# Prefetch of the last expert's final down-projection weight pairs in the MoE phase, with the semaphore counts that go with it

A Trainium2 kernel in raw Bass, reviewed for correctness before it was run.

## The reference

~~~python
import jax, jax.numpy as jnp
from jax import lax
import numpy as np
D_MODEL = 1024
BATCH = 1
SEQ = 256
DEPTH = 2
LRU_WIDTH = 512
LRU_BLOCKS = 8
LRU_BLOCK = LRU_WIDTH // LRU_BLOCKS
LRU_C = 8.0
CONV_WIDTH = 4
RWKV_HEADS = 8
RWKV_HEAD = 64
RWKV_WIDTH = RWKV_HEADS * RWKV_HEAD
W_LORA = 64
A_LORA = 64
G_LORA = 128
LN_X_EPS = 1e-5 * RWKV_HEAD
MLSTM_HEADS = 8
MLSTM_HEAD = 128
MLSTM_WIDTH = MLSTM_HEADS * MLSTM_HEAD
MLSTM_CHUNK = 128
D_FF = 2816
N_EXPERTS = 8
TOP_K = 2
EXPERT_BLOCK = 256
RMS_EPS = 1e-6
EVEN_IN = 2 * LRU_WIDTH + 3 * RWKV_WIDTH + W_LORA + A_LORA + G_LORA
ODD_IN = 2 * MLSTM_WIDTH + 2 * MLSTM_HEADS
kernel_name = 'hybrid_rglru_rwkv7_mlstm_moe'
def rms_norm(x, w):
    x32 = x.astype(jnp.float32)
    y = x32 * lax.rsqrt(jnp.mean(x32 * x32, axis=-1, keepdims=True) + RMS_EPS)
    return y.astype(x.dtype) * w
def causal_dwconv(x, w, b):
    y = lax.conv_general_dilated(
        x, w[:, None, :].astype(x.dtype), window_strides=(1,),
        padding=[(w.shape[0] - 1, 0)],
        dimension_numbers=('NWC', 'WIO', 'NWC'),
        feature_group_count=x.shape[-1])
    return y + b
def token_shift(x):
    return jnp.pad(x, ((0, 0), (1, 0), (0, 0)))[:, :-1]
def swiglu(x, w1, w3, w2):
    return (jax.nn.silu(x @ w1) * (x @ w3)) @ w2
def linear_recurrence(a, b):
    def combine(l, r):
        return l[0] * r[0], r[0] * l[1] + r[1]
    return lax.associative_scan(combine, (a, b), axis=1)[1]
def rg_lru(xc, gate_a_w, gate_a_b, gate_x_w, gate_x_b, lam):
    B, S, _ = xc.shape
    xb = xc.reshape(B, S, LRU_BLOCKS, LRU_BLOCK)
    r = jax.nn.sigmoid(jnp.einsum('bsgi,gij->bsgj', xb, gate_a_w).reshape(B, S, LRU_WIDTH) + gate_a_b)
    i = jax.nn.sigmoid(jnp.einsum('bsgi,gij->bsgj', xb, gate_x_w).reshape(B, S, LRU_WIDTH) + gate_x_b)
    log_a = -LRU_C * r * jax.nn.softplus(-lam)
    is_first = (jnp.arange(S) == 0)[None, :, None]
    mult = jnp.where(is_first, 1.0, jnp.sqrt(-jnp.expm1(2.0 * log_a)))
    return linear_recurrence(jnp.exp(log_a), mult * i * xc)
def rwkv7_scan(r, w, k, v, kk, a):
    B, S, H, N = r.shape
    def step(state, inp):
        r_t, w_t, k_t, v_t, kk_t, a_t = inp
        sa = jnp.einsum('bhvk,bhk->bhv', state, -kk_t)
        state = (state * w_t[:, :, None, :]
                 + sa[..., None] * (kk_t * a_t)[:, :, None, :]
                 + v_t[..., None] * k_t[:, :, None, :])
        return state, jnp.einsum('bhvk,bhk->bhv', state, r_t)
    xs = tuple(jnp.moveaxis(t, 1, 0) for t in (r, w, k, v, kk, a))
    _, y = lax.scan(step, jnp.zeros((B, H, N, N), jnp.float32), xs)
    return jnp.moveaxis(y, 0, 1)
def rwkv7_mix(p_rw, shift_mu, w0, w_up, a0, a_up, g_up, k_k, k_a, r_k, ln_x_w, ln_x_b):
    B, S, _ = p_rw.shape
    p = p_rw.astype(jnp.float32)
    p = p + shift_mu * (token_shift(p) - p)
    cuts = [RWKV_WIDTH, 2 * RWKV_WIDTH, 3 * RWKV_WIDTH, 3 * RWKV_WIDTH + W_LORA,
            3 * RWKV_WIDTH + W_LORA + A_LORA]
    r, k, v, xw, xa, xg = jnp.split(p, cuts, axis=-1)
    w_log = -jax.nn.softplus(-(w0 + jnp.tanh(xw) @ w_up)) - 0.5
    decay = jnp.exp(-jnp.exp(w_log))
    a = jax.nn.sigmoid(a0 + xa @ a_up)
    g = jax.nn.sigmoid(xg) @ g_up
    def heads(t):
        return t.reshape(B, S, RWKV_HEADS, RWKV_HEAD)
    kk = heads(k * k_k)
    kk = kk / jnp.maximum(jnp.sqrt(jnp.sum(kk * kk, axis=-1, keepdims=True)), 1e-12)
    r, k, v, decay, a = heads(r), heads(k), heads(v), heads(decay), heads(a)
    k = k * (1.0 + (a - 1.0) * k_a.reshape(RWKV_HEADS, RWKV_HEAD))
    y = rwkv7_scan(r, decay, k, v, kk, a)
    mu = jnp.mean(y, axis=-1, keepdims=True)
    var = jnp.mean(jnp.square(y - mu), axis=-1, keepdims=True)
    y = ((y - mu) * lax.rsqrt(var + LN_X_EPS)).reshape(B, S, RWKV_WIDTH) * ln_x_w + ln_x_b
    bonus = jnp.sum(r * k * r_k, axis=-1, keepdims=True) * v
    y = y + bonus.reshape(B, S, RWKV_WIDTH)
    return y * g
def mlstm_chunkwise(q, k, v, ig, logf):
    B, H, S, dk = q.shape
    dv = v.shape[-1]
    L = MLSTM_CHUNK
    nc = S // L
    q = q * (dk ** -0.5)
    def chunks(t):
        return jnp.moveaxis(t.reshape(t.shape[:2] + (nc, L) + t.shape[3:]), 2, 0)
    causal = jnp.tril(jnp.ones((L, L), dtype=bool))
    def step(carry, inp):
        C, n, m = carry
        qc, kc, vc, igc, lfc = inp
        b = jnp.cumsum(lfc, axis=-1)
        dlog = jnp.where(causal, b[..., :, None] - b[..., None, :] + igc[..., None, :], -jnp.inf)
        inter = b + m[..., None]
        m_t = jnp.maximum(inter, jnp.max(dlog, axis=-1))
        dmat = jnp.exp(dlog - m_t[..., None])
        s = jnp.einsum('bhtd,bhsd->bhts', qc, kc) * dmat
        sc = jnp.exp(inter - m_t)
        num = sc[..., None] * jnp.einsum('bhtd,bhde->bhte', qc, C) + jnp.einsum('bhts,bhse->bhte', s, vc)
        den = sc * jnp.einsum('bhtd,bhd->bht', qc, n) + jnp.sum(s, axis=-1)
        h = num / jnp.maximum(jnp.abs(den), jnp.exp(-m_t))[..., None]
        b_last = b[..., -1]
        wlog = b_last[..., None] - b + igc
        m_new = jnp.maximum(b_last + m, jnp.max(wlog, axis=-1))
        wts = jnp.exp(wlog - m_new[..., None])
        dec = jnp.exp(b_last + m - m_new)
        C = dec[..., None, None] * C + jnp.einsum('bhs,bhsd,bhse->bhde', wts, kc, vc)
        n = dec[..., None] * n + jnp.einsum('bhs,bhsd->bhd', wts, kc)
        return (C, n, m_new), h
    init = (jnp.zeros((B, H, dk, dv), jnp.float32), jnp.zeros((B, H, dk), jnp.float32),
            jnp.zeros((B, H), jnp.float32))
    _, h = lax.scan(step, init, (chunks(q), chunks(k), chunks(v), chunks(ig), chunks(logf)))
    return jnp.moveaxis(h, 0, 2).reshape(B, H, S, dv)
def moe_swiglu(xn, w_router, w1, w3, w2):
    B, S, D = xn.shape
    T = B * S
    M = T * TOP_K
    xt = xn.reshape(T, D)
    logits = (xt @ w_router).astype(jnp.float32)
    top_logit, top_idx = lax.top_k(logits, TOP_K)
    gates = jax.nn.softmax(top_logit, axis=-1)
    flat_e = top_idx.reshape(-1)
    flat_tok = jnp.repeat(jnp.arange(T, dtype=jnp.int32), TOP_K)
    order = jnp.argsort(flat_e)
    sorted_e = flat_e[order]
    sorted_tok = flat_tok[order]
    sorted_g = gates.reshape(-1)[order]
    counts = jnp.bincount(flat_e, length=N_EXPERTS)
    padded = ((counts + EXPERT_BLOCK - 1) // EXPERT_BLOCK) * EXPERT_BLOCK
    start = jnp.cumsum(counts) - counts
    pend = jnp.cumsum(padded)
    pstart = pend - padded
    dest = pstart[sorted_e] + (jnp.arange(M) - start[sorted_e])
    P = ((M + EXPERT_BLOCK - 1) // EXPERT_BLOCK + N_EXPERTS) * EXPERT_BLOCK
    nblk = P // EXPERT_BLOCK
    buf = jnp.zeros((P, D), xn.dtype).at[dest].set(xt[sorted_tok])
    blk_e = jnp.clip(jnp.searchsorted(pend, jnp.arange(nblk) * EXPERT_BLOCK, side='right'),
                     0, N_EXPERTS - 1)
    def expert_block(args):
        xb, e = args
        return swiglu(xb, w1[e], w3[e], w2[e])
    yb = lax.map(expert_block, (buf.reshape(nblk, EXPERT_BLOCK, D), blk_e))
    y_slot = yb.reshape(P, D)[dest] * sorted_g[:, None].astype(xn.dtype)
    out = jnp.zeros((T, D), xn.dtype).at[sorted_tok].add(y_slot)
    return out.reshape(B, S, D)
def even_layer(x, norm_mix, w_in, conv_w, conv_b, gate_a_w, gate_a_b, gate_x_w, gate_x_b,
               lam, shift_mu, w0, w_up, a0, a_up, g_up, k_k, k_a, r_k, ln_x_w, ln_x_b,
               w_out, norm_ffn, ffn_w1, ffn_w3, ffn_w2):
    xn = rms_norm(x, norm_mix)
    p = xn @ w_in
    lru_x = p[..., :LRU_WIDTH]
    lru_gate = p[..., LRU_WIDTH:2 * LRU_WIDTH]
    p_rw = p[..., 2 * LRU_WIDTH:]
    xc = causal_dwconv(lru_x, conv_w, conv_b).astype(jnp.float32)
    h = rg_lru(xc, gate_a_w, gate_a_b, gate_x_w, gate_x_b, lam)
    y_lru = h * jax.nn.gelu(lru_gate.astype(jnp.float32), approximate=True)
    y_rw = rwkv7_mix(p_rw, shift_mu, w0, w_up, a0, a_up, g_up, k_k, k_a, r_k, ln_x_w, ln_x_b)
    y = jnp.concatenate([y_lru, y_rw], axis=-1).astype(x.dtype)
    x = x + y @ w_out
    return x + swiglu(rms_norm(x, norm_ffn), ffn_w1, ffn_w3, ffn_w2)
def odd_layer(x, norm_mix, w_in, conv_w, conv_b, wq, wk, wv, ig_b, fg_b, mh_norm_w, w_out,
              norm_ffn, router, moe_w1, moe_w3, moe_w2):
    B, S, _ = x.shape
    xn = rms_norm(x, norm_mix)
    p = xn @ w_in
    x_m = p[..., :MLSTM_WIDTH]
    z = p[..., MLSTM_WIDTH:2 * MLSTM_WIDTH]
    ig_pre = p[..., 2 * MLSTM_WIDTH:2 * MLSTM_WIDTH + MLSTM_HEADS]
    fg_pre = p[..., 2 * MLSTM_WIDTH + MLSTM_HEADS:]
    xc = jax.nn.silu(causal_dwconv(x_m, conv_w, conv_b))
    xch = xc.reshape(B, S, MLSTM_HEADS, MLSTM_HEAD)
    q = jnp.einsum('bshi,hij->bhsj', xch, wq).astype(jnp.float32)
    k = jnp.einsum('bshi,hij->bhsj', xch, wk).astype(jnp.float32)
    v = jnp.einsum('bshi,hij->bhsj', x_m.reshape(B, S, MLSTM_HEADS, MLSTM_HEAD), wv).astype(jnp.float32)
    ig = jnp.moveaxis((ig_pre + ig_b).astype(jnp.float32), 2, 1)
    logf = jnp.moveaxis(jax.nn.log_sigmoid((fg_pre + fg_b).astype(jnp.float32)), 2, 1)
    h = jnp.moveaxis(mlstm_chunkwise(q, k, v, ig, logf), 1, 2)
    h = h * lax.rsqrt(jnp.mean(h * h, axis=-1, keepdims=True) + RMS_EPS)
    h = h.reshape(B, S, MLSTM_WIDTH) * mh_norm_w
    h = jax.nn.sigmoid(z.astype(jnp.float32)) * h
    x = x + h.astype(x.dtype) @ w_out
    return x + moe_swiglu(rms_norm(x, norm_ffn), router, moe_w1, moe_w3, moe_w2)
def setup_inputs(seed: int = 0) -> dict:
    key = jax.random.key(seed)
    ks = iter(jax.random.split(key, 64))
    D = D_MODEL
    def nrm(shape, scale):
        return scale * jax.random.normal(next(ks), shape, jnp.float32)
    def gain(n):
        return 1.0 + nrm((n,), 0.05)
    u = jax.random.uniform(next(ks), (LRU_WIDTH,), jnp.float32, 0.9, 0.999)
    base = u ** (1.0 / LRU_C)
    lam = jnp.log(base) - jnp.log1p(-base)
    return {
        'x': nrm((BATCH, SEQ, D), 1.0),
        'l0_norm_mix': gain(D),
        'l0_w_in': nrm((D, EVEN_IN), D ** -0.5),
        'l0_conv_w': nrm((CONV_WIDTH, LRU_WIDTH), CONV_WIDTH ** -0.5),
        'l0_conv_b': nrm((LRU_WIDTH,), 0.02),
        'l0_gate_a_w': nrm((LRU_BLOCKS, LRU_BLOCK, LRU_BLOCK), LRU_BLOCK ** -0.5),
        'l0_gate_a_b': nrm((LRU_WIDTH,), 0.1),
        'l0_gate_x_w': nrm((LRU_BLOCKS, LRU_BLOCK, LRU_BLOCK), LRU_BLOCK ** -0.5),
        'l0_gate_x_b': nrm((LRU_WIDTH,), 0.1),
        'l0_lru_lambda': lam,
        'l0_shift_mu': jax.random.uniform(next(ks), (EVEN_IN - 2 * LRU_WIDTH,), jnp.float32),
        'l0_w0': jnp.linspace(-6.0, 1.0, RWKV_WIDTH, dtype=jnp.float32) + nrm((RWKV_WIDTH,), 0.1),
        'l0_w_up': nrm((W_LORA, RWKV_WIDTH), 0.1),
        'l0_a0': nrm((RWKV_WIDTH,), 0.1),
        'l0_a_up': nrm((A_LORA, RWKV_WIDTH), 0.1),
        'l0_g_up': nrm((G_LORA, RWKV_WIDTH), G_LORA ** -0.5),
        'l0_k_k': 0.85 + nrm((RWKV_WIDTH,), 0.05),
        'l0_k_a': gain(RWKV_WIDTH),
        'l0_r_k': nrm((RWKV_HEADS, RWKV_HEAD), 0.1),
        'l0_ln_x_w': gain(RWKV_WIDTH),
        'l0_ln_x_b': nrm((RWKV_WIDTH,), 0.02),
        'l0_w_out': nrm((LRU_WIDTH + RWKV_WIDTH, D), (LRU_WIDTH + RWKV_WIDTH) ** -0.5),
        'l0_norm_ffn': gain(D),
        'l0_ffn_w1': nrm((D, D_FF), D ** -0.5),
        'l0_ffn_w3': nrm((D, D_FF), D ** -0.5),
        'l0_ffn_w2': nrm((D_FF, D), D_FF ** -0.5),
        'l1_norm_mix': gain(D),
        'l1_w_in': nrm((D, ODD_IN), D ** -0.5),
        'l1_conv_w': nrm((CONV_WIDTH, MLSTM_WIDTH), CONV_WIDTH ** -0.5),
        'l1_conv_b': nrm((MLSTM_WIDTH,), 0.02),
        'l1_wq': nrm((MLSTM_HEADS, MLSTM_HEAD, MLSTM_HEAD), MLSTM_HEAD ** -0.5),
        'l1_wk': nrm((MLSTM_HEADS, MLSTM_HEAD, MLSTM_HEAD), MLSTM_HEAD ** -0.5),
        'l1_wv': nrm((MLSTM_HEADS, MLSTM_HEAD, MLSTM_HEAD), MLSTM_HEAD ** -0.5),
        'l1_ig_b': nrm((MLSTM_HEADS,), 0.1),
        'l1_fg_b': jnp.linspace(3.0, 6.0, MLSTM_HEADS, dtype=jnp.float32) + nrm((MLSTM_HEADS,), 0.1),
        'l1_mh_norm_w': gain(MLSTM_WIDTH),
        'l1_w_out': nrm((MLSTM_WIDTH, D), MLSTM_WIDTH ** -0.5),
        'l1_norm_ffn': gain(D),
        'l1_router': nrm((D, N_EXPERTS), D ** -0.5),
        'l1_moe_w1': nrm((N_EXPERTS, D, D_FF), D ** -0.5),
        'l1_moe_w3': nrm((N_EXPERTS, D, D_FF), D ** -0.5),
        'l1_moe_w2': nrm((N_EXPERTS, D_FF, D), D_FF ** -0.5),
        'final_norm': gain(D),
    }
def reference(x, l0_norm_mix, l0_w_in, l0_conv_w, l0_conv_b, l0_gate_a_w, l0_gate_a_b,
              l0_gate_x_w, l0_gate_x_b, l0_lru_lambda, l0_shift_mu, l0_w0, l0_w_up, l0_a0,
              l0_a_up, l0_g_up, l0_k_k, l0_k_a, l0_r_k, l0_ln_x_w, l0_ln_x_b, l0_w_out,
              l0_norm_ffn, l0_ffn_w1, l0_ffn_w3, l0_ffn_w2,
              l1_norm_mix, l1_w_in, l1_conv_w, l1_conv_b, l1_wq, l1_wk, l1_wv, l1_ig_b,
              l1_fg_b, l1_mh_norm_w, l1_w_out, l1_norm_ffn, l1_router, l1_moe_w1,
              l1_moe_w3, l1_moe_w2, final_norm):
    layer_params = [
        (l0_norm_mix, l0_w_in, l0_conv_w, l0_conv_b, l0_gate_a_w, l0_gate_a_b, l0_gate_x_w,
         l0_gate_x_b, l0_lru_lambda, l0_shift_mu, l0_w0, l0_w_up, l0_a0, l0_a_up, l0_g_up,
         l0_k_k, l0_k_a, l0_r_k, l0_ln_x_w, l0_ln_x_b, l0_w_out, l0_norm_ffn, l0_ffn_w1,
         l0_ffn_w3, l0_ffn_w2),
        (l1_norm_mix, l1_w_in, l1_conv_w, l1_conv_b, l1_wq, l1_wk, l1_wv, l1_ig_b, l1_fg_b,
         l1_mh_norm_w, l1_w_out, l1_norm_ffn, l1_router, l1_moe_w1, l1_moe_w3, l1_moe_w2),
    ]
    for layer in range(DEPTH):
        if layer % 2 == 0:
            x = even_layer(x, *layer_params[layer])
        else:
            x = odd_layer(x, *layer_params[layer])
    return rms_norm(x, final_norm)
_drawn_inputs = setup_inputs
def setup_inputs(seed=0):
    import zlib
    import numpy as np
    out = dict(_drawn_inputs(seed))
    spreads = {}
    factors = {'l1_conv_b': 3.163, 'l1_ig_b': 64.0}
    for name, (base, spread) in spreads.items():
        noise = np.random.default_rng([zlib.crc32(name.encode()), seed]).standard_normal(out[name].shape)
        drawn = base * np.exp(spread * noise) if base else spread * noise
        out[name] = __import__('jax').numpy.asarray(drawn.astype(out[name].dtype))
    for name, factor in factors.items():
        out[name] = (out[name] * factor).astype(out[name].dtype)
    return out
~~~

## The kernel before

This version passed the check below.

Parts that the change does not touch are left out, as marked.

~~~python
from contextlib import ExitStack
import numpy as np
import concourse.bass as bass
from concourse import mybir
ALU = mybir.AluOpType
ACT = mybir.ActivationFunctionType
AX = mybir.AxisListType
F32 = mybir.dt.float32
I32 = mybir.dt.int32
U32 = mybir.dt.uint32
U8 = mybir.dt.uint8
P = 128
T = 256
D = 1024
KD = D // P
CH = T // P
F = 2816
NF = F // P
RS = NF // 2
NPAIR = NF // 2
ND = KD // 2
NPROD = 7
STARTS = 7
P1, P6, P5, P7, P4, P2, P3 = range(1, NPROD + 1)
E = 8
HD = 64
L = 64
NC = T // L
LV = 6
DECAY = float(np.exp(-0.5))
SLOTS = 96
PASSES = -(-T // SLOTS)
HALF = F // 2
QN = HALF // 4
NB = QN // 32
STAGES = 2 * E
UNITS = STAGES * KD
PAIRED = E * NB
USLOTS = 10
OVER_SLOTS = 6
DSLOTS = 8
OVER_PAIRS = 6
GATHERS = ((0, 1), (1, 4), (4, 8))
SMALL = (1, 4, 7)
SMALL_CAP = 64
ORDER = [7] + [SMALL.index(p) if p in SMALL else len(SMALL) + [q for q in range(1, E) if q not in SMALL].index(p) for p in range(1, E)]
VECS = {}
NV = 0
# ... lines 49 to 55 left out
EPS, MEAN_D, ONES, BLK, IDENT, BLKM, SU, FLOOR, IOTA, ROWS = [2 * (i > 0) + P * (i - (i > 0)) for i in range(10)]
MASKS, LOW, EYE = ROWS + P, ROWS + 2 * P, ROWS + 2 * P + (LV - 1) * L
MEANS, PICK = EYE + L, EYE + L + 32
TOK, QUARTER, EVEN, ODD = [PICK + 32 + i for i in (0, 2, 4, 5)]
RANKS, FIRST_KEY, SHORT, CAPS = [PICK + 40 + E * i for i in range(4)]
ROWS_LAST = PICK + 40 + 4 * E
NCONST = ROWS_LAST + P
# ... lines 63 to 98 left out
def hybrid_rglru_rwkv7_mlstm_moe(nc, A, out):
    ctx = ExitStack()
    with ctx:
        def sb(name, shape, dt=F32):
            return ctx.enter_context(nc.sbuf_tensor(name, shape, dt))
        def sem(name):
            return ctx.enter_context(nc.semaphore(name))
        REG = RS * D
        W = sb("W", [P, 3 * REG + D])
        RA, RB, RC = 0, REG, 2 * REG
        x = sb("x", [P, KD, T])
        xn = sb("xn", [P, KD, T])
        SN = 12900
        SLOT9, PAIR4, PAIR5, PAIR6 = 12640, 8544, 10592, 6496
        S = sb("S", [P, SLOT9 + 8 * QN])
# ... lines 114 to 118 left out
        ps = ctx.enter_context(nc.psum_tensor("ps", [P, 8, 512], F32))
# ... lines 120 to 128 left out
        WIN_BLOCKS = [(20, 2), (12, 2), (14, 2), (8, 4), (0, 4), (16, 4), (4, 4)]
# ... lines 130 to 150 left out
        AR = view(S, take(2048), "p (j c a t) -> p j c a t", j=4, c=NC, a=2, t=L)
# ... lines 152 to 165 left out
        KB = RA + 2048
# ... lines 167 to 171 left out
        XX = view(W, RA, "p (q x j t) -> p q x j t", q=4, x=2, j=4, t=L)
        NR = view(W, KB, "p (q j a t) -> p q j a t", q=4, j=4, a=2, t=L)
        RBt = view(W, KB + 2048, "p (q j t) -> p q j t", q=4, j=4, t=L)
        M = view(W, KB + 3072, "p (q j t) -> p q j t", q=4, j=4, t=L)
        Z = view(W, KB + 4096, "p (q j t) -> p q j t", q=4, j=4, t=L)
        ML = view(W, KB + 5120, "p (l q j t) -> p l q j t", l=LV - 1, q=4, j=4, t=L)
        RHS = view(W, KB + 5120, "p (c u j v) -> p c u j v", c=CH, u=2, j=4, v=HD)
# ... lines 179 to 181 left out
        ST = view(W, KB + 11264, "p (c j v) -> p c j v", c=NC - 1, j=4, v=HD)
        XB = KB + 12288
# ... lines 184 to 186 left out
        U = view(W, XB + 6144, "p (c u j v) -> p c u j v", c=CH, u=2, j=4, v=HD)
# ... lines 188 to 190 left out
        OMM = misc[:, 48:62]
        OKA = misc[:, 62:66]
        DSC = misc[:, 66:82].rearrange("p (j c) -> p j c", j=4)
# ... lines 194 to 197 left out
        TMP = RA + 20480
# ... lines 199 to 242 left out
        SG = view(S, take(E * T), "p (e t) -> p e t", e=E, t=T)
        OH = view(S, take(CH * E * SLOTS), "p (c e s) -> p c e s", c=CH, e=E, s=SLOTS)
# ... lines 245 to 250 left out
        UN = 2 * 4 * QN
        assert at <= PAIR6 + 2 * D <= PAIR4
        slots = [W[:, UN * i:UN * (i + 1)] for i in range(9)] + [S[:, SLOT9:SLOT9 + UN]]
        w13 = [slot.rearrange("p (w q n) -> p w q n", w=2, q=4, n=QN) for slot in slots]
        xg_over = view(W, UN * OVER_SLOTS, "p (e k s) -> p e k s", e=E, k=KD, s=SLOTS)
        at1 = UN * 9
        w2t = [W[:, at1 + 2 * D * i:at1 + 2 * D * (i + 1)] for i in range(4)] + [S[:, at:at + 2 * D] for at in (PAIR4, PAIR5, PAIR6)]
        w2t += [x[:, :, :].rearrange("p k t -> p (k t)")]
        at1 += 2 * D * 4
        ye = W[:, at1:at1 + D]
# ... lines 261 to 264 left out
        LAST = UNITS - KD
        wrow = slots[LAST % USLOTS][:, 0:D]
        slot_sel = [cf[:, MASKS:MASKS + T], cf[:, MASKS + T:MASKS + 2 * T], ye[:, 768:768 + T]]
        token_of = (rt[:, 0:2, :], rt[:, 12:14, :], rt[:, 10:12, :])
# ... lines 269 to 283 left out
        m_rows = nc.dram_tensor("m_rows", (8, T), F32, kind="Internal").ap()
        x_rows = nc.dram_tensor("x_rows", (T, D), F32, kind="Internal").ap()
        in_x, in_con, in_late = sem("in_x"), sem("in_con"), sem("in_late")
        in_d = [sem(f"in_d{i}") for i in range(7)] + [in_x]
        in_win = in_d[0:7]
        in_wo0 = sem("in_wo0")
        in_u = [sem(f"in_u{i}") for i in range(9)] + [in_late]
        in_f13, in_f2 = in_u[0:3], in_u[3:7]
        U_BASE, D_BASE = [4, 4, 3, 1, 1, 1, 1, 0, 0, 3], 1
        in_xm, in_z, in_qkv, in_wo1, in_rt, in_wrt = sem("in_xm"), sem("in_z"), sem("in_qkv"), sem("in_wo1"), sem("in_rt"), sem("in_wrt")
# ... lines 294 to 320 left out
        up_done, silu_done, hid_done, prod = [sem(n) for n in ("up_done", "silu_done", "hid_done", "prod")]
        xw_done, raw_out, tw_done = sem("xw_done"), sem("raw_out"), sem("tw_done")
        u1_out, U1 = lgate_out, 4
        u2_out, U2 = scaled, 2
        u3_out, U3 = low_done, LV - 2
        c_done, C0 = lgelu, 1
        sx_done, SX0 = ln_c, 1
        hs_done, HS0 = lth, 1
        td_done, TD0 = st_out, NC - 1
        gt_done, p1, rows_in, row_m, rows_done, gtr_done, gtok_out = [sem(n) for n in
            ("gt_done", "p1", "rows_in", "row_m", "rows_done", "gtr_done", "gtok_out")]
        xm_out, z_out, conv1, xc_done, qkv_done, qk_out, kv_out = [sem(n) for n in
            ("xm_out", "z_out", "conv1", "xc_done", "qkv_done", "qk_out", "kv_out")]
        kq_done, dlog_done, exp_done, sT_done, nd_done, nd_out = [sem(n) for n in
            ("kq_done", "dlog_done", "exp_done", "sT_done", "nd_done", "nd_out")]
        rden_done, rms_done, yt_done, ytr_done, y1_done = [sem(n) for n in
            ("rden_done", "rms_done", "yt_done", "ytr_done", "y1_done")]
        wrt_done, parts_out, ms_out = sem("wrt_done"), sem("parts_out"), sem("ms_out")
        lg_done, tk_done, tk_out, rt_exp_in, rt_exp, sel_done, pos_done, count_out, slots_done, flag_done = [sem(n) for n in
            ("lg_done", "tk_done", "tk_out", "rt_exp_in", "rt_exp", "sel_done", "pos_done", "count_out", "slots_done", "flag_done")]
        count_done = sem("count_done")
        oh_done, ohg_done, sgt_done, sg_out = [sem(n) for n in ("oh_done", "ohg_done", "sgt_done", "sg_out")]
        m_u, m_silu, m_hid, m_ht, m_d, m_yout, m_sc, m_add, m_gather, m_xg = [sem(n) for n in
            ("m_u", "m_silu", "m_hid", "m_ht", "m_d", "m_yout", "m_sc", "m_add", "m_gather", "m_xg")]
        pool_io, g_in, sel_made = sem("pool_io"), sem("g_in"), sem("sel_made")
        pos_shifted, PS0 = flag_done, 1
        xs_done, XS0 = lam_exp, 1
        y_half, YH0 = xt_init, 1
        in_wf, WF0 = in_wo0, 16
        rr_done, RR0 = z_done, 1
        ix_done, IX0 = sp4_done, 1
        xg_done, XG0 = omm_done, 3
        ADDS = 4 * E
        def unit_slot(n, u):
            return u % (OVER_SLOTS if n else USLOTS)
        def unit_in(n, u):
            s = unit_slot(n, u)
            before = U_BASE[s]
            for m in range(n):
                before += len([v for v in range(UNITS) if unit_slot(m, v) == s])
            return 16 * (before + u // (OVER_SLOTS if n else USLOTS) + 1)
        def pair_slot(n, v):
            return v % (OVER_PAIRS if n else DSLOTS)
        def pair_in(n, v):
            s = pair_slot(n, v)
            before = D_BASE
            for m in range(n):
                before += len([i for i in range(PAIRED) if pair_slot(m, i) == s])
            return 16 * (before + v // (OVER_PAIRS if n else DSLOTS) + 1)
        def adds(n, e):
            return 4 * e if n == 0 else ADDS + (2 * E + 2) * (n - 1) + 2 * e
        def xgs(n):
            return 0 if n == 0 else 20 * n - 16
        def sgs(n):
            return 0 if n == 0 else 4 * n - 3
        def tiles(n, g):
            return (0, 2) if n == 0 and g // 2 in SMALL else (0, 1, 2)
        def hids(n, g):
            return sum(len(tiles(m, i)) for m in range(n) for i in range(STAGES)) + sum(len(tiles(n, i)) for i in range(g))
        def yts(n):
            return 0 if n == 0 else (E + 1) * n - 1
        def gins(e):
            return sum(16 * len(tiles(0, 2 * i)) for i in range(1, e + 1))
        SQ = {"mix0": 0, "ffn0": 1, "mix1": 2, "ffn1": 3, "final": 4}
        def pairs_behind(g, k):
            e, turns = (g - 1) // 2, {}
            if g in (0, STAGES - 1):
                return ()
            if g == 1:
                turns = {3: (0,), 5: (1,), 6: (2,), 7: (3, 4)}
            elif g % 2:
                turns = {2: (0,), 4: (1,), 5: (2,), 7: (3, 4)}
            else:
                turns = {1: (5,), 2: (6,), 4: (7,), 5: (8,), 7: (9, 10)}
            return [(e, p) for p in turns.get(k, ())]
        block = ctx.enter_context(nc.Block())
        TURNS = [("project", i) for i in range(10)] + [("gate", i) for i in range(4)] + [("project", 10)]
        PAIRS = []
# ... lines 399 to 401 left out
        SHIFTED = (0, 1, 2, 3, 4, 7, 8)
        MIXAT = {8 + i: i for i in range(4)} | {12 + i: 4 + i for i in range(4)} | {16 + i: 8 + i for i in range(4)} | {20: 12, 21: 13}
# ... lines 404 to 409 left out
        TA, TB = slice(0, P), slice(P, 2 * P)
        @block.sync
        def _(sp):
# ... lines 413 to 447 left out
            sp.dma_start(wgt, A["wgt"].rearrange("p (k n) -> p k n", k=KD)).then_inc(in_rt, 16)
            sp.wait_ge(prod, prods(NPAIR + 1, NPROD))
            load2(3)
            sp.wait_ge(prod, prods(NPAIR + 2, NPROD))
            sp.dma_start(wqkv, A["wqkv"].rearrange("p (a h n) -> p a h n", a=3, h=8)).then_inc(in_qkv, 16)
            sp.wait_ge(prod, prods(NPAIR + 3, NPROD))
            sp.dma_start(wz, w[:, :, D:2 * D]).then_inc(in_z, 16)
            sp.dma_start(wrt, A["wrt"].rearrange("p (k e) -> p k e", k=KD)).then_inc(in_wrt, 16)
            sp.wait_ge(row_m, 1)
            sp.dma_start(m_rows, row[:, 2, :]).then_inc(in_m, 16)
            sp.wait_ge(in_m, IM0 + 16)
            for h in range(8):
                sp.dma_start(m_all[:, h, :], m_rows[h:h + 1, :].broadcast_to([P, T])).then_inc(in_m, 16)
            u13 = A["moe13"].rearrange("(u p) n -> u p n", p=P)
            u2 = A["moe2"].rearrange("(u p) n -> u p n", p=P)
            expert = {}
            def read_experts():
                for p in range(1, E):
                    expert[p] = sp.value_load(chosen_expert[0:1, p:p + 1], min_val=1, max_val=E - 1)
            def chosen_rows(src, p, i, n):
                at = sp.snap(expert[p] * n + i, min_val=n, max_val=E * n - 1)
                return src[bass.ds(at, 1)].rearrange("u p n -> (u p) n")
            def load_u(n, u):
                p, i = divmod(u, 2 * KD)
                src = chosen_rows(u13, p, i, 2 * KD) if p else u13[u]
                sp.dma_start(w13[unit_slot(n, u)], src.rearrange("p (w q n) -> p w q n", w=2, q=4)).then_inc(in_u[unit_slot(n, u)], 16)
            def load_d(n, v):
                p, i = divmod(v, NB)
                src = chosen_rows(u2, p, i, NB) if p else u2[v]
                sp.dma_start(w2t[pair_slot(n, v)], src).then_inc(in_d[pair_slot(n, v)], 16)
            def refill_unit(n, u):
                ahead = OVER_SLOTS if n else USLOTS
                if u + ahead < UNITS:
                    sp.wait_ge(m_u, UNITS * n + u + 1)
                    load_u(n, u + ahead)
            def refill_up(n, g):
                for k in range(KD):
                    refill_unit(n, g * KD + k)
            def refill_down(n, pair):
                ahead = OVER_PAIRS if n else DSLOTS
                if pair + ahead < PAIRED:
                    sp.wait_ge(m_d, PAIRED * n + pair + 1)
                    load_d(n, pair + ahead)
            def first_refills():
                for g in range(STAGES):
                    for k in range(KD):
                        refill_unit(0, g * KD + k)
                        if g * KD + k == KD + 2:
                            sp.wait_ge(ix_done, IX0 + 1)
                            load_d(0, 6)
                        for e, p in pairs_behind(g, k):
                            if NB * e + p + DSLOTS < NB * (E - 1):
                                refill_down(0, NB * e + p)
                for pair in range(NB * (E - 1) - DSLOTS, PAIRED - DSLOTS):
                    refill_down(0, pair)
                sp.wait_ge(m_u, LAST + 1)
                sp.dma_start(wrow, A["wf"].broadcast_to([P, D])).then_inc(in_wf, 16)
            def refills(n):
                refill_up(n, 0)
                for e in range(E):
                    refill_up(n, 2 * e + 1)
                    for p in range(5):
                        refill_down(n, NB * e + p)
                    if e < E - 1:
                        refill_up(n, 2 * e + 2)
                    for p in range(5, NB):
                        refill_down(n, NB * e + p)
            load_u(0, 9)
            load_d(0, 3)
            sp.wait_ge(p1, 4)
            sp.dma_start(wo1, A["l1_w_out"].rearrange("(k p) n -> p k n", p=P)).then_inc(in_wo1, 16)
            sp.wait_ge(p1, 8)
            for i in (4, 5, 6, 7):
                load_u(0, i)
            sp.wait_ge(nd_done, 8)
            for i in range(4):
                load_u(0, i)
            load_d(0, 5)
            sp.wait_ge(wo1_part, WP0 + 1)
            load_u(0, 8)
            sp.wait_ge(wo1_part, WP0 + 2)
            load_d(0, 0)
            sp.wait_ge(y1_done, 8)
            load_d(0, 4)
            sp.wait_ge(wo_done, 8)
            load_d(0, 1)
            load_d(0, 2)
            sp.wait_ge(tk_done, 4)
            sp.wait_ge(mean_done, 4)
            load_d(0, 7)
            sp.wait_ge(flag_done, 1)
            over = sp.value_load(flag[0:1, 0:1], min_val=0, max_val=1)
            read_experts()
            first_refills()
            with sp.If(over != 0):
                sp.wait_ge(in_wf, WF0 + 16)
                for n in range(1, PASSES):
                    read_experts()
                    sp.wait_ge(m_u, UNITS * n)
                    for i in range(OVER_SLOTS):
                        load_u(n, i)
                    sp.wait_ge(m_d, NB * E * n)
                    for v in range(OVER_PAIRS):
                        load_d(n, v)
                    if n == 1:
                        sp.wait_ge(m_add, adds(1, 0))
                        sp.wait_ge(pool_io, 16 * CH)
                        for c in range(CH):
                            sp.dma_start(xback[:, c, :], x_rows[P * c:P * (c + 1), :]).then_inc(in_xr, 16)
                    refills(n)
                sp.wait_ge(m_u, UNITS * PASSES)
                sp.dma_start(wrow, A["wf"].broadcast_to([P, D])).then_inc(in_wf, 16)
            for c, i in ((0, 0), (0, 1), (1, 0), (1, 1)):
                sp.wait_ge(xn_done, 3 * KD + 4 + 2 * c + i + 1)
                sp.dma_start(out[c * P:(c + 1) * P, 512 * i:512 * (i + 1)], xtok[:, c, 512 * i:512 * (i + 1)]).then_inc(stored, 16)
            sp.wait_ge(stored, 16 * 4)
        @block.gpsimd
        def _(pool):
            nc.gpsimd.memset(lxp[:, :, 0:3], 0.0).then_inc(zeroed, 1)
            pool.wait_ge(in_late, 48)
            pool.wait_ge(proj, 1)
            nc.gpsimd.tensor_copy(XX[:, :, :, :, :].rearrange("p q x j t -> p (q x j) t"),
                                  con(EYE, n=L).unsqueeze(1).broadcast_to([P, 32, L])).then_inc(xt_init, 1)
            pool.wait_ge(e_done, 2)
            pool.wait_ge(ops_done, 1)
            for src, dst in ((Bm, Bs), (Kt, Ks)):
                nc.gpsimd.tensor_tensor(dst.rearrange("p j (c t) -> p (j c) t", c=NC), src[:, :, :].rearrange("p j (c t) -> p (j c) t", c=NC),
                                        DSC.rearrange("p j c -> p (j c)").unsqueeze(2).broadcast_to([P, 4 * NC, L]), ALU.mult).then_inc(scaled, 1)
            pool.wait_ge(m_raw, 2)
            for lv in range(2, LV):
                nc.gpsimd.tensor_tensor(ML[:, lv - 1].rearrange("p q j t -> p (q j) t"), M[:, :, :, :].rearrange("p q j t -> p (q j) t"),
# ... lines 579 to 596 left out
        def _(pe):
# ... lines 598 to 617 left out
            def project(turn):
# ... lines 619 to 624 left out
                for u in range(2):
                    for k in range(KD):
                        if i == 2 and u == 0:
                            pe.wait_ge(xn_done, k + 1)
                        ins = mm(ps[:, turn % 4, u * T:(u + 1) * T], win[b][:, k, c0 + u * P:c0 + (u + 1) * P],
                                 xn[:, k, :], k == 0, k == KD - 1)
                ins.then_inc(proj, 1)
            def lru_gate(turn):
# ... lines 633 to 637 left out
                ins.then_inc(lgate, 1)
            def pair(i):
                c2, kind = divmod(i, 3)
                b0 = 4 + 2 * (i % 2)
# ... lines 642 to 655 left out
                ins.then_inc(pair_done, 1)
            def transposed(i, src):
                for c in range(CH):
                    for j in range(4):
                        ins = nc.tensor.transpose(ps[:, 4 + (2 * i + c) % 4, j * P:(j + 1) * P], src[:, j, c * P:(c + 1) * P], con(IDENT))
                    ins.then_inc(tr_done, 1)
            for half_k in range(2):
                pe.wait_ge((in_win[0], in_win2)[half_k], 16)
                for u in range(2):
                    for k in range(4 * half_k, 4 * half_k + 4):
                        pe.wait_ge(xw_done, k + 1)
                        ins = mm(ps[:, 0, u * T:(u + 1) * T], win[0][:, k, u * P:(u + 1) * P], xwa[:, k, :],
                                 k == 0 and u == 0, k == KD - 1, skip_group_check=True)
            ins.then_inc(proj, 1)
            summed_mean(0, 4, xn)
# ... lines 671 to 706 left out
            pe.wait_ge(g_out, 1)
            pair(0)
            pe.wait_ge(bonus_out, 1)
            pair(1)
            project(8)
            pair(2)
            pair(3)
            project(9)
            pair(4)
            pair(5)
            pe.wait_ge(conv0, 1)
            for turn in range(10, 14):
# ... lines 719 to 753 left out
            def values_in(c2):
                for j in range(4):
                    for u in range(2):
                        for par in range(2):
                            ins = mm(ps[half(u), par, cols(c2, j)], NR[half(u), 2 * c2 + par, j, 0, :], Vt[half(u), c2, j, half(par)],
                                     c2 == 0 and j == 0, c2 == 0 and u == 0, skip_group_check=True)
                return ins
            def values_state(c):
                c2, u = divmod(c, 2)
                for j in range(4):
                    for par in range(2):
                        mm(ps[half(par), 4 + u, cols(c2, j)], Ktk[half(u), c2, j, half(par)], Vt[half(u), c2, j, half(par)],
                           c2 == 0 and j == 0, False, skip_group_check=True)
            def values_out(u):
                for c2 in range(CH):
                    for j in range(4):
                        for par in range(2):
                            mm(ps[half(par), 6 + u, cols(c2, j)], Vt[half(u), c2, j, half(par)], NR[half(u), 2 * c2 + par, j, 1, :],
                               c2 == 0 and j == 0, False, skip_group_check=True)
            values_in(0)
            values_in(1).then_inc(nv_done, 1)
# ... lines 775 to 810 left out
            def project_out(w, ds, ks):
                for d in ds:
                    for k in ks:
                        ins = mm(ps[:, d // 2, (d % 2) * T:(d % 2 + 1) * T], w[:, k, d * P:(d + 1) * P],
                                 xn[:, k, :], k == 0 and d % 2 == 0, k == KD - 1, skip_group_check=True)
                    if d % 2 and ks[-1] == KD - 1:
                        ins.then_inc(wo_done, 1)
                return ins
# ... lines 819 to 833 left out
            def up_unscaled(f):
                pe.wait_ge(in_f13[0], 16)
                for k in range(KD):
                    pe.wait_ge(xw_done, KD + k + 1)
                    for a in range(2):
                        ins = mm(ps[:, 4 + f, a * T:(a + 1) * T], f13[0][:, a, k, f * P:(f + 1) * P], xw0[:, k, :],
                                 k == 0 and a == 0, k == KD - 1, skip_group_check=True)
                ins.then_inc(up_done, 1)
            def product(q, r, first, weights, moving):
                sides, kn = weights.shape[1], weights.shape[2]
                for a in range(sides):
                    for k in range(kn):
                        ins = mm(ps[:, region(q, r), a * P:(a + 1) * P], weights[:, a, k, :], moving[:, k, :],
                                 first and a == 0 and k == 0, k == kn - 1, skip_group_check=True)
                ins.then_inc(prod, 1)
            def up_pair(p):
# ... lines 850 to 909 left out
            def project_unscaled(i):
                for k in range(KD):
                    pe.wait_ge(xw_done, 2 * KD + k + 1)
                    for u in range(2):
                        ins = mm(ps[:, 6 + i, u * T:(u + 1) * T], wxm[:, k, (2 * i + u) * P:(2 * i + u + 1) * P], xw1[:, k, :],
                                 k == 0 and u == 0, k == KD - 1, skip_group_check=True)
                ins.then_inc(p1, 1)
            pe.wait_ge(in_xm, 32)
# ... lines 918 to 1049 left out
            def gather(n, i):
                e0, e1 = GATHERS[i]
                pe.wait_ge(oh_done, 2 * n + (1 if i == 0 else 2))
                if n:
                    pe.wait_ge(xs_done, XS0 + 2 * CH)
                o, w = (e1 - e0) * SLOTS, KD * n * len(GATHERS)
                for k in range(KD):
                    if i == 0:
# ... lines 1058 to 1092 left out
            def scatter(n, e, c):
                if n == 0 and e < E - 1:
                    if c == 0:
                        pe.wait_ge(m_yout, e + 1)
# ... lines 1097 to 1100 left out
                    for i in range(2):
                        ins = mm(ps[:, 6 + i, :], slot_sel[0][half(i), t], ye[half(i), 0:512], True, e in SMALL, skip_group_check=True)
                        if e in SMALL:
                            ins.then_inc(m_sc, 1)
                    for odd in range(2) if e not in SMALL else ():
                        for i in range(2):
                            ins = mm(ps[:, 6 + i, T * odd:T * odd + T], slot_sel[1 + odd][half(i), t], ye[half(i), 512:768], False, odd == 1, skip_group_check=True)
# ... lines 1108 to 1123 left out
                for i in range(2):
                    if e == E - 1 and c == 0:
                        pe.wait_ge(m_yout, yts(n) + e + i + 1)
                        pe.wait_ge(y_half, YH0 + 2 * n + i - 1)
# ... lines 1128 to 1130 left out
            def up(n, g):
                e = g // 2
                if g >= 4 and g % 2 == 0 and n:
                    pe.wait_ge(m_add, adds(n, e - 1))
                if n == 0 and g == 0:
                    pe.wait_ge(count_out, 1)
                if n == 0 and g >= 2 and g % 2 == 0:
                    pe.wait_ge(xg_done, XG0 + e)
                if n and g in (0, 2, 8):
                    pe.wait_ge(m_xg, xgs(n) + {0: 4, 2: 12, 8: 20}[g])
                before = (n, g - 1) if g else (n - 1, STAGES - 1)
                for k in range(KD):
                    u = g * KD + k
                    pe.wait_ge(in_u[unit_slot(n, u)], unit_in(n, u))
                    rows = xg_over[:, e] if n else xg[:, (e + 1) % 2]
                    if n == 0 and g == 0:
                        pe.wait_ge(m_xg, k // 2 + 1)
                    for t in tiles(n, g):
                        if k == 0 and (n or g):
                            pe.wait_ge(m_hid, hids(*before) + (tiles(*before).index(t) + 1 if t in tiles(*before) else 0))
                        for w in range(2):
                            for q in range(4):
                                ins = mm(ps[32 * q:32 * q + 32, 2 * t + w, 0:QN], rows[:, k, 32 * t:32 * t + 32],
                                         w13[unit_slot(n, u)][:, w, q, :], k == 0, k == KD - 1)
                    ins.then_inc(m_u, 1)
                    if n == 0 and g == 0 and k < 2:
                        gather_first(k + 2)
                    if n == 0 and g % 2 and g >= 3 and k < CH:
                        scatter(0, (g - 3) // 2, k)
                    for e2, p in pairs_behind(g, k) if n == 0 else ():
                        down(0, e2, p)
            def down(n, e, p):
                if p == 0:
                    pe.wait_ge(m_ht, hids(n, 2 * e + 1))
                    if n or e:
                        pe.wait_ge(m_yout, yts(n) + e)
                    if n == 0 and e:
                        pe.wait_ge(m_add, adds(0, e))
                    if n == 0 and e == 0:
                        pe.wait_ge(ix_done, IX0 + 1)
                        pe.wait_ge(sg_out, 1)
                if p == 5:
                    pe.wait_ge(m_ht, hids(n, 2 * e + 2))
                v = NB * e + p
                pe.wait_ge(in_d[pair_slot(n, v)], pair_in(n, v))
                w2p = w2t[pair_slot(n, v)].rearrange("p (u n) -> p u n", u=2)
                for turn in range(2 if n == 0 and e in SMALL else 3):
                    if turn == 2 and n == 0 and e < E - 1:
                        for u in range(2):
                            h, b = divmod(2 * p + u, NB)
                            for g in range(4):
                                ins = mm(ps[32 * g:32 * g + 32, 7, 0:T], hidT[:, h, 1, 32 * b:32 * b + 32], w2p[:, u, T * g:T * (g + 1)],
                                         p == 0 and u == 0, p == NB - 1 and u == 1, skip_group_check=True)
                        continue
                    for g in range(4):
                        i, odd = divmod(g, 2)
                        u, t = (odd, 1) if turn == 2 else (turn, 2 * odd)
                        h, b = divmod(2 * p + u, NB)
                        ins = mm(ps[32 * g:32 * g + 32, 6 + turn // 2, :], hidT[:, h, t, 32 * b:32 * b + 32],
                                 w2p[:, u, 512 * i:512 * (i + 1)], p == 0 and turn != 1, p == NB - 1 and turn != 0,
                                 skip_group_check=True)
                ins.then_inc(m_d, 1)
            def first_experts():
                slot_rows()
                scatter_matrices(0)
                for g in range(1, STAGES):
                    up(0, g)
                for p in range(NB):
                    down(0, E - 1, p)
                for c in range(CH):
                    scatter(0, E - 1, c)
            def experts(n):
                gather(n, 0)
                up(n, 0)
                scatter_matrices(n)
# ... lines 1206 to 1211 left out
                for e in range(E):
                    if e < E - 1:
                        up(n, 2 * e + 2)
                    for p in range(5, NB):
                        down(n, e, p)
                    if e < E - 1:
# ... lines 1218 to 1236 left out
        def _(act):
# ... lines 1238 to 1242 left out
            A_ = nc.scalar.activation
# ... lines 1244 to 1432 left out
            def gathered(n, i):
                e0, e1 = GATHERS[i]
                for k in range(KD):
                    if i == 0:
                        act.wait_ge(m_gather, xgs(n) + k // 2 + 1)
                        src = ps[:, k // 2 if n else 6 + k // 2 % 2, (k % 2) * (e1 - e0) * SLOTS:(k % 2 + 1) * (e1 - e0) * SLOTS]
                    else:
                        act.wait_ge(m_gather, xgs(n) + 4 + 8 * (i - 1) + k + 1)
                        src = ps[:, 6 + k % 2, 0:(e1 - e0) * SLOTS]
                    ins = A_(xg_over[:, e0:e1, k, :] if n else xg[:, 1:2, k, :], src.rearrange("p (e s) -> p e s", e=e1 - e0), ACT.Copy, scale=col("moe_norm" if i else "l1_norm_ffn", k))
                    if i or k % 2:
                        ins.then_inc(m_xg, 1)
# ... lines 1445 to 1448 left out
            def gate(n, g):
                act.wait_ge(m_u, KD * (STAGES * n + g + 1))
                for j, t in enumerate(tiles(n, g)):
                    i = hids(n, g) + j
# ... lines 1453 to 1455 left out
            def expert_out(n, e):
                act.wait_ge(m_d, NB * (E * n + e + 1))
                if n == 0:
                    if e:
# ... lines 1460 to 1518 left out
        def _(dve):
            V = nc.vector
# ... lines 1521 to 1616 left out
            def conv(js):
                for j in js:
                    step(V.tensor_scalar(xc0[:, j, :], lxp[:, j, 3:259], col("l0_conv_w", 12 + j), col("l0_conv_b", j), ALU.mult, ALU.add))
                    for w in (2, 1, 0):
                        ins = V.scalar_tensor_tensor(xc0[:, j, :], lxp[:, j, w:w + T], col("l0_conv_w", 4 * w + j), xc0[:, j, :], ALU.mult, ALU.add)
                        step(ins, conv0 if (j, w) == (3, 0) else dve_seq)
            def pair(i):
                c2, kind = divmod(i, 3)
                dve.wait_ge(pair_done, i + 1)
                for par in range(2):
                    q, src = 2 * c2 + par, ps[:, 4 + 2 * (i % 2) + par, :]
                    wide = src.rearrange("p (j a t) -> p j a t", j=4, a=2)
                    narrow = src[:, 0:T].rearrange("p (j t) -> p j t", j=4)
                    if kind == 0:
                        ins = V.tensor_tensor(NR[:, q].rearrange("p j a t -> p j (a t)"), src.rearrange("p (j n) -> p j n", j=4),
                                              con(MASKS).unsqueeze(1).broadcast_to([P, 4, P]), ALU.mult)
                    elif kind == 1:
# ... lines 1634 to 1643 left out
            dve.wait_ge(xt_init, 1)
            pair(0)
            pair(1)
            shift(7)
            conv((2,))
            pair(2)
            pair(3)
            shift(8)
            conv((3,))
            pair(4)
            pair(5)
            for i, dst in enumerate((Vt, Vt, Bt, Bt)):
                dve.wait_ge(tr_done, i + 1)
# ... lines 1657 to 1718 left out
            def residual(k0, done, count, weight=None, dst=None, squares=None):
# ... lines 1720 to 1722 left out
                for d in range(4):
# ... lines 1724 to 1726 left out
                    for k in (2 * d, 2 * d + 1) if weight else ():
                        dve.wait_ge(res_done, k0 + k + 1)
                        V.tensor_scalar(dst[:, k, :], x[:, k, :], col(weight, k), None, ALU.mult).then_inc(xw_done, 1)
                    if weight and d >= 2:
                        squares_added(2 * d - 2)
                if weight:
# ... lines 1733 to 2028 left out
            row_matrices(range(0, 1)).then_inc(oh_done, 1)
            def slots():
                dve.wait_ge(rr_done, RR0 + 1)
                V.tensor_tensor(rowsel[:, 0:16, :], ps[:, 6, :].rearrange("p (b s) -> p b s", s=32),
# ... lines 2033 to 2081 left out
            def last_out(n):
                dve.wait_ge(m_d, NB * E * (n + 1))
                for i in range(2):
                    V.tensor_copy(ye[64:128, 512 * i:512 * (i + 1)], ps[64 * i:64 * i + 64, 7, :]).then_inc(y_half, 1)
            def hidden(n, g):
                e, h = divmod(g, 2)
                for j, t in enumerate(tiles(n, g)):
# ... lines 2089 to 2094 left out
                    if t == 0:
                        if g == 0:
                            dve.wait_ge(sgt_done, sgs(n + 1))
                        if g >= 2:
                            dve.wait_ge(m_d, NB * (E * n + e - 1) + (NB if h else 6))
                    V.transpose(hidT[:, h, t, :], hid).then_inc(m_ht, 1)
            def experts(n):
                hidden(n, 0)
                if n == 0:
                    slots()
                if n == 0:
                    gathered(1)
# ... lines 2107 to 2109 left out
                for e in range(E):
                    if e < E - 1:
# ... lines 2112 to 2116 left out
                        hidden(n, 2 * e + 3)
                        if n == 0 and e + 3 < E:
                            gathered(e + 3)
                        if n:
# ... lines 2121 to 2164 left out
def inputs_of(i):
# ... lines 2166 to 2204 left out
    w13 = np.stack([by_rows(a(name)) for name in ("l1_moe_w1", "l1_moe_w3")], 4)
    o["moe13"] = np.ascontiguousarray(w13).reshape(UNITS * P, 8 * QN)
    w2 = a("l1_moe_w2").reshape(E, 4, 2, NB, 32, D).transpose(0, 2, 3, 1, 4, 5)
    o["moe2"] = np.ascontiguousarray(w2.reshape(PAIRED, 2, P, D).transpose(0, 2, 1, 3)).reshape(PAIRED * P, 2 * D)
    o["cf"], o["lm"] = constants()
    return o
def kernel(**inputs):
# ... lines 2212 to 2215 left out
    A = {k[3:]: nc.dram_tensor(k, v.shape, mybir.dt.from_np(v.dtype), kind="ExternalInput").ap() for k, v in arrays.items()}
    out = nc.dram_tensor("out", (T, D), F32, kind="ExternalOutput").ap()
# ... lines 2218 to 2221 left out
~~~

## The change

In the first MoE pass the last three down-projection weight pairs had to wait for one of the eight pair slots to drain. The change sends pairs 85, 86 and 87 into up-projection unit slots that hold no further unit, so their loads start while the last up stage is still running. PE reads those three pairs from the unit slots and waits on the unit-slot semaphores. The overflow-pass counts and the reload order are adjusted to match.

~~~diff
--- before.py
+++ after.py
@@ -346,8 +346,9 @@
         pos_shifted, PS0 = flag_done, 1
         xs_done, XS0 = lam_exp, 1
         y_half, YH0 = xt_init, 1
         in_wf, WF0 = in_wo0, 16
+        LATE = {PAIRED - 3: UNITS - USLOTS, PAIRED - 2: UNITS - USLOTS + 1, PAIRED - 1: UNITS - USLOTS + 3}
         rr_done, RR0 = z_done, 1
         ix_done, IX0 = sp4_done, 1
         xg_done, XG0 = omm_done, 3
         ADDS = 4 * E
@@ -357,16 +358,18 @@
             s = unit_slot(n, u)
             before = U_BASE[s]
             for m in range(n):
                 before += len([v for v in range(UNITS) if unit_slot(m, v) == s])
+            if n:
+                before += len([v for v in LATE if unit_slot(0, LATE[v]) == s])
             return 16 * (before + u // (OVER_SLOTS if n else USLOTS) + 1)
         def pair_slot(n, v):
             return v % (OVER_PAIRS if n else DSLOTS)
         def pair_in(n, v):
             s = pair_slot(n, v)
             before = D_BASE
             for m in range(n):
-                before += len([i for i in range(PAIRED) if pair_slot(m, i) == s])
+                before += len([i for i in range(PAIRED) if pair_slot(m, i) == s and not (m == 0 and i in LATE)])
             return 16 * (before + v // (OVER_PAIRS if n else DSLOTS) + 1)
         def adds(n, e):
             return 4 * e if n == 0 else ADDS + (2 * E + 2) * (n - 1) + 2 * e
         def xgs(n):
@@ -473,8 +476,12 @@
                 sp.dma_start(w13[unit_slot(n, u)], src.rearrange("p (w q n) -> p w q n", w=2, q=4)).then_inc(in_u[unit_slot(n, u)], 16)
             def load_d(n, v):
                 p, i = divmod(v, NB)
                 src = chosen_rows(u2, p, i, NB) if p else u2[v]
+                if n == 0 and v in LATE:
+                    room = unit_slot(0, LATE[v])
+                    sp.dma_start(slots[room][:, 0:2 * D], src).then_inc(in_u[room], 16)
+                    return
                 sp.dma_start(w2t[pair_slot(n, v)], src).then_inc(in_d[pair_slot(n, v)], 16)
             def refill_unit(n, u):
                 ahead = OVER_SLOTS if n else USLOTS
                 if u + ahead < UNITS:
@@ -497,11 +504,13 @@
                             load_d(0, 6)
                         for e, p in pairs_behind(g, k):
                             if NB * e + p + DSLOTS < NB * (E - 1):
                                 refill_down(0, NB * e + p)
-                for pair in range(NB * (E - 1) - DSLOTS, PAIRED - DSLOTS):
+                for pair in range(NB * (E - 1) - DSLOTS, PAIRED - DSLOTS - len(LATE)):
                     refill_down(0, pair)
-                sp.wait_ge(m_u, LAST + 1)
+                for v in sorted(LATE):
+                    sp.wait_ge(m_u, LATE[v] + 1)
+                    load_d(0, v)
                 sp.dma_start(wrow, A["wf"].broadcast_to([P, D])).then_inc(in_wf, 16)
             def refills(n):
                 refill_up(n, 0)
                 for e in range(E):
@@ -543,11 +552,11 @@
                 sp.wait_ge(in_wf, WF0 + 16)
                 for n in range(1, PASSES):
                     read_experts()
                     sp.wait_ge(m_u, UNITS * n)
+                    sp.wait_ge(m_d, PAIRED * n)
                     for i in range(OVER_SLOTS):
                         load_u(n, i)
-                    sp.wait_ge(m_d, NB * E * n)
                     for v in range(OVER_PAIRS):
                         load_d(n, v)
                     if n == 1:
                         sp.wait_ge(m_add, adds(1, 0))
@@ -1171,10 +1180,14 @@
                         pe.wait_ge(sg_out, 1)
                 if p == 5:
                     pe.wait_ge(m_ht, hids(n, 2 * e + 2))
                 v = NB * e + p
-                pe.wait_ge(in_d[pair_slot(n, v)], pair_in(n, v))
-                w2p = w2t[pair_slot(n, v)].rearrange("p (u n) -> p u n", u=2)
+                if n == 0 and v in LATE:
+                    pe.wait_ge(in_u[unit_slot(0, LATE[v])], unit_in(0, LATE[v]) + 16)
+                    w2p = slots[unit_slot(0, LATE[v])][:, 0:2 * D].rearrange("p (u n) -> p u n", u=2)
+                else:
+                    pe.wait_ge(in_d[pair_slot(n, v)], pair_in(n, v))
+                    w2p = w2t[pair_slot(n, v)].rearrange("p (u n) -> p u n", u=2)
                 for turn in range(2 if n == 0 and e in SMALL else 3):
                     if turn == 2 and n == 0 and e < E - 1:
                         for u in range(2):
                             h, b = divmod(2 * p + u, NB)
~~~

## The check

The check is the build for the chip, then a run in the instruction-level simulator with its race detector on. The run must end, and the outputs must be finite and agree with the reference within bounds. The ways it can end:

A. it passes
B. a data race: two accesses to the same memory (SBUF, PSUM or DRAM) that nothing orders, a PSUM bank conflict among them
C. a semaphore race: a wait that different increments can meet, or an increment or clear that is not ordered with a wait and can change what the wait sees
D. deadlock or hang: instructions wait on each other for ever, whether the build finds the cycle, the simulator stops, or the run times out
E. NaN or inf turns up in an output or on the way
F. wrong values: finite, but they differ from the reference by more than the check allows
G. a read of memory that was never written or still holds another tile's data, or an access out of bounds
H. the build refuses the kernel: no space, an operand or instruction that the hardware rules do not allow, or a check of the builder such as low-precision accumulation
I. the chip stops the program with an error

## The review, before the run

**Which rooms are borrowed.** With `UNITS` 128, `USLOTS` 10 and `PAIRED` 88, `LATE` is {85: 118, 86: 119, 87: 121}, so the rooms are slots 8, 9 and 1. A refill happens only if `u + ahead < UNITS`, that is u ≤ 117. Units 118 to 127 are therefore the last tenants of their slots. Unit 120, slot 0, is skipped because `wrow` takes it. A slot is 2816 columns and a pair needs 2048, so the slice fits, including slot 9 in `S`.

**Write after read on the room.** SP runs `sp.wait_ge(m_u, LATE[v] + 1)`, giving 119, 120 and 122. `m_u` rises on the last matmul of each unit, and PE completes matmuls in order. The old weights are therefore consumed before the DMA starts. The previous DMA on that semaphore has also landed, since PE had to wait for it.

**Read after write.** PE waits for `unit_in(0, LATE[v]) + 16`.
- Slot 8: base 0 plus 12 units is 192, so it waits for 208.
- Slot 9: base 3 plus 12 units is 240, so it waits for 256.
- Slot 1: base 4 plus 13 units is 272, so it waits for 288.

Each is the exact full count after the extra load, and no other increment can supply it in pass 0.

**Coverage of pair loads.** Pairs 0 to 7 are loaded by explicit calls. The main loop loads 8 to 76 (`NB * e + p + DSLOTS < NB * (E - 1)`). The tail loop is now range(69, 77), which loads 77 to 84. `LATE` loads 85 to 87. Nothing is skipped or loaded twice, and `refill_down(0, …)` can no longer reach a `LATE` pair.

**Progress.** The tail waits reach `m_d` ≥ 77. Pair 76 is expert 6, p = 10, which `pairs_behind(14, 7)` issues right after unit 119. PE then needs units 120 to 127, which SP has already issued. `m_u` ≥ 122 follows at g = 15, k = 1. PE first needs a late pair at `down(0, 7, 8)`, after all of `up(0, 15)`. There is no cycle.

**`wrow`.** It used to wait for `m_u` ≥ 121. The last `LATE` wait is 122, which covers unit 120's read of slot 0. It now loads earlier than before, because the old `m_d` ≥ 80 wait no longer precedes it. The only visible earlier tenant is still unit 120.

**Overflow passes, counts.** `unit_in` for n ≥ 1 adds one on slot 1 only; slots 8 and 9 are outside `OVER_SLOTS` = 6. For example `unit_in(1, 1)` = 16·(4+13+1+0+1) = 304, with 18 loads before it. `pair_in` drops pair 85 from slot 5; 86 and 87 belong to slots 6 and 7, which overflow passes do not use. Both formulas match the DMAs issued.

**Overflow passes, reuse.** Slot 1 now holds pair 87, so `load_u(1, 1)` must follow `down(0, 7, 10)`. The moved `sp.wait_ge(m_d, PAIRED * n)` stands before the `load_u` loop and does that. Waiting for `m_d` earlier cannot hang, because a pass's downs never need the next pass's units. `xg_over` spans columns 16896 to 23040 and so overlaps slot 8. Its writers wait for `m_gather` from pass-1 gathers, which PE issues after `first_experts`.

**Layout and scope.** `slots[...][:, 0:2 * D]` split as `(u n)` has the same shape as a `w2t` slot, and `chosen_rows` supplies the same [128, 2048] block. The DVE function's local `slots()` does not shadow the list used by SP and PE. Numerics and PSUM targets are unchanged.

**Least trust.** Omitted lines could place another tail buffer, such as `xback` or final-norm scratch, in slots 1, 8 or 9. The visible `xback` load waits for `adds(1, 0)` = 32, after every pass-0 scatter, and SP has also waited for `m_d` ≥ 88. The final norm likewise needs expert 7's adds. In `W`, slots, pair slots and `ye` fill 34560 of 34816 columns, so little room is left for another tenant.

Chances: A 91%, B 3%, C 1%, D 2%, E 0.5%, F 1%, G 0.5%, H 1%, I 0%.

Forecast: A

## The result

The version passed the check. It also gave the right result on a Trainium2 chip.

## Which parts matter

Each of these was run through the same check:

- the change without its part at lines 477 to 477 (from `sp.dma_start(w2t[pair_slot(n, v)], src).then_inc(in_d[pair_slot(n, v)]`) of the kernel before: failed with a data race ("RaceCondition: Single-core race (core 0) / WRITE(S) without proper synchronization with prior op WRITE(S) that updates in_d5 to 176, but this WRITE only waited on in_d5 >= 160. Both are SDMA packets (numbered per (queue, engine) ring, over the whole run, in the order their producers registered them): prior is packets on HWDGE queue of SP (qSPDynamicHW) engines 0,1,2,3,4,5,6,7,8,9,10,11,12,13,14,15 (#248 on engine 0); current is packets on HWDGE queue of SP (qSPDynamicHW) engines 0,1,2,3,4,5,6,7,8,9,10,11,12,13,14,15 (#256 on engine 0): same ring (engine ")
- the change without its part at lines 501 to 503 (from `for pair in range(NB * (E - 1) - DSLOTS, PAIRED - DSLOTS):`) of the kernel before: passed the check
- the change without its part at lines 547 to 1176 (from `for i in range(OVER_SLOTS):`) of the kernel before: deadlocked ("DeadlockException: Deadlock detected! / simulate(): machine quiescent with 45 timeline(s) still parked — deadlock: /   core 0 I-11923: parked on DeviceAcquire { device: Engine { engine: PE, component: WAIT_STAGE }, role: OTHER, parts: DeviceParts { mask: 65535, mode: 0 } }")

## Why

The version passed the check and gave the right result on a Trainium2 chip. `LATE` is {85: 118, 86: 119, 87: 121}, so pairs 85, 86 and 87 go to unit slots 8, 9 and 1. `refill_unit` issues nothing once `u + ahead` reaches 128, so units 118 to 127 are the last units in their slots in pass 0. Unit 120 is left out because `wrow` uses slot 0.

**Freeing the room.** SP runs `sp.wait_ge(m_u, LATE[v] + 1)`, which is 119, 120 and 122. Each unit's last matmul raises `m_u`, and the Trainium skill's TensorE page says matmuls finish in program order. The unit has therefore been read when the DMA starts. PE had also waited for that unit's own load, so the earlier write to the slot has landed.

**What the redirect carries.** With the branch in `load_d` left out, pair 85 went back to `w2t[5]` under the same `m_u` waits, and the run failed with a data race. Pair 77 sits in that slot, and its load brings `in_d5` to 16·(1+9+1) = 176. The last `m_d` wait SP has passed is 77, which does not cover pair 77. SP's knowledge of that slot ends at pair 69, which is 16·(1+8+1) = 160. These are the two numbers in the message. These `m_u` waits are met before PE reaches pair 77, so they free the unit slots and do not cover `w2t[5]`.

**Reading the right count.** PE waits for `unit_in(0, LATE[v]) + 16`, which is 208, 256 and 288. Each is the full count after the extra load. Without `+ 16` the wait would be met by the unit's own load, and PE could read the room too early (not run).

**What the PE branch carries.** One run left out both the PE branch and the moved overflow wait, and it deadlocked. In code order, PE reaches `down(0, 7, 8)` after all of stage 15. It then waits on `in_d[5]` for `pair_in(0, 85)` = 16·(1+10+1) = 192. SP issues pair 85 in `first_refills`, but its increment goes to `in_u[8]`.

`in_d[5]` holds one base load plus pairs 5, 13 to 77, eleven loads, so it stops at 176. The next load on it could only be in an overflow pass, after `m_d` reaches 88, which PE cannot supply. The message names PE in its wait stage, which fits. The tie to this particular wait comes from the counts.

**The earlier issue is only timing.** Leaving out the new tail loop and its `m_u` waits still passed. The old loop then calls `refill_down(0, 77)` to `refill_down(0, 79)`, which wait for `m_d` of 78 to 80 before loading the `LATE` pairs. Pair 77 is issued after all of `up(0, 15)`, so those waits also imply that every unit has been read. The `m_u` waits move the loads earlier. Either set of waits covers the last reads of these three unit slots in pass 0.

**Overflow passes.** `unit_in` adds one load on slot 1, and `pair_in` drops pair 85 from slot 5. Slots 8 and 9, and pair slots 6 and 7, are outside the overflow rotation. `sp.wait_ge(m_d, PAIRED * n)` now stands before `load_u(n, i)`, so slot 1 is not overwritten before pair 87 is read.

**Not settled.** Nothing shown says whether the checked inputs set `over`, so the overflow counts and the moved wait rest on reading. The only run that left the moved wait out also left out the PE branch, and it stopped there. No run left out the changes to `unit_in` and `pair_in`.

## On a chip

The chip run gave the right result, so for the inputs run there the pass-0 handover of the rooms showed no fault on hardware. It does not show whether the overflow branch ran, because nothing printed gives the value of `over`. That PE's wait for the full count means the data has landed rests on the Trainium skill's DMA page: only the full 16 of a DMA means all its data is there, and here each room has one load in flight at a time.

## The review in hindsight

The forecast was right. Two steps decided it. The first was working out the room counts (208, 256, 288) together with `sp.wait_ge(m_u, LATE[v] + 1)`. The second was the coverage count, in which the tail loop loads 77 to 84 and `LATE` loads 85 to 87.

The left-out runs bear out the parts of the review they touch. The race with the redirect removed, and the deadlock with the PE branch and the moved overflow wait removed, both fit the pairing that the review checked: DMA target, freeing wait, semaphore and consumer wait must agree.

The review took the `m_u` waits as the guard of the rooms, which they are in this version. The run without the new tail loop shows that the older `m_d` waits guard them as well. The review also treated the overflow passes as settled by counting. The counts agree, but no run shown isolates them.

## What to carry to other kernels

When a load is moved into a borrowed buffer, check that four things agree: the destination, the semaphore it increments, the consumer's wait and view, and the wait that frees the buffer. Leaving the destination on the old slot under the new waits gave a write race here, and leaving the consumer on the old semaphore gave, by the counts, the deadlock. Work out the final value of both the old and the new semaphore, and ask which wait proves that the last tenant has been read. A wait that frees one family of slots need not free another; whether it does depends on the order in which the consumer reads them.
